# A change to a kernel

A Trainium2 kernel in Tile. Each change is traced through the code before it is run; then its result is given, and at the end why.

## The inputs

From the reference program:

~~~python
D_MODEL = 1024
BATCH = 1
SEQ = 512
DEPTH = 2
GRID_W = 64
CTX_LEN = 256
MIX_WIDTH = 2 * D_MODEL
SSD_WIDTH = D_MODEL
SSD_HEADDIM = 64
SSD_HEADS = SSD_WIDTH // SSD_HEADDIM
SSD_GROUPS = 2
SSD_HPG = SSD_HEADS // SSD_GROUPS
SSD_STATE = 128
SSD_GN = SSD_GROUPS * SSD_STATE
SSD_CONV_DIM = SSD_WIDTH + 2 * SSD_GN
SSD_CONV_K = 5
SSD_CHUNK = 128
GLA_WIDTH = D_MODEL // 2
GLA_HEADS = 4
GLA_DK = GLA_WIDTH // (2 * GLA_HEADS)
GLA_DV = GLA_WIDTH // GLA_HEADS
GLA_RANK = 16
GLA_TAU = 16.0
GLA_CHUNK = 64
S5_WIDTH = D_MODEL // 2
S5_GROUP = 16
S5_GROUPS = S5_WIDTH // S5_GROUP
S5_STATE = 64
IN_SIZES = (SSD_WIDTH, SSD_CONV_DIM, 2 * SSD_HEADS,
            GLA_HEADS * GLA_DK, GLA_HEADS * GLA_DK, GLA_WIDTH, GLA_WIDTH, 2 * GLA_RANK,
            S5_WIDTH, S5_WIDTH)
IN_DIM = sum(IN_SIZES)
EPS = 1e-6
kernel_name = "hymba_style_ssd_gla_s5_prefix_dit"
~~~

The reference program's inputs, by name, type and shape:

~~~text
x: float32 [1, 512, 1024]
c: float32 [1, 1024]
ctx: float32 [1, 256, 1024]
c_ctx: float32 [1024]
norm_w: float32 [2, 1024]
mod_w: float32 [2, 1024, 3072]
mod_b: float32 [2, 3072]
w_in: float32 [2, 1024, 5184]
w_out: float32 [2, 2048, 1024]
ssd_conv_w: float32 [2, 5, 1536]
ssd_conv_b: float32 [2, 1536]
ssd_a_log: float32 [2, 2, 16]
ssd_dt_bias: float32 [2, 2, 16]
ssd_d: float32 [2, 16]
ssd_norm_w: float32 [2, 1024]
gla_w_lr: float32 [2, 2, 16, 256]
gla_b_lr: float32 [2, 2, 256]
gla_norm_w: float32 [2, 128]
s5_lam_re: float32 [2, 2, 32, 64]
s5_lam_im: float32 [2, 2, 32, 64]
s5_log_step: float32 [2, 2, 32]
s5_b_re: float32 [2, 32, 64, 16]
s5_b_im: float32 [2, 32, 64, 16]
s5_c_re: float32 [2, 2, 32, 16, 64]
s5_c_im: float32 [2, 2, 32, 16, 64]
s5_d: float32 [2, 512]
s5_glu_w: float32 [2, 512, 1024]
s5_glu_b: float32 [2, 1024]
final_norm_w: float32 [1024]
~~~

## The kernel

This version passes the check below. Parts that the changes do not touch are left out, as marked.

~~~python
import math
from contextlib import ExitStack
import concourse.bass as bass
import concourse.tile as tile
from concourse import mybir
from concourse._compat import with_exitstack
F32 = mybir.dt.float32
F32R = mybir.dt.float32r
I32 = mybir.dt.int32
U8 = mybir.dt.uint8
BF16 = mybir.dt.bfloat16
AF = mybir.ActivationFunctionType
ALU = mybir.AluOpType
ADD, SUB, MUL, MIN, MAX = ALU.add, ALU.subtract, ALU.mult, ALU.min, ALU.max
D = 1024
LC, LL = 256, 512
NT = LC + LL
EPS = 1e-6
NBLK = 40
BZ, BX, BB, BC, BQ, BK, BV, BGG, BU, BSG = 0, 8, 16, 18, 20, 22, 24, 28, 32, 36
PAR = {}
_n = 0
# ... lines 23 to 27 left out
NPAR = _n
POOL_CONV, POOL_NORM, POOL_FIN = (1,), (3, 5, 7), (0, 2, 4)
STEPS = [(0, 1), (1, 0), (2, 5), (3, 4), (4, 3), (5, 2)]
# ... lines 31 to 46 left out
):
    nc = tc.nc
    V, S, G, PE = nc.vector, nc.scalar, nc.gpsimd, nc.tensor
    dma = nc.sync.dma_start
    cpool = ctx.enter_context(tc.tile_pool(name="cpool", bufs=1))
    sb = ctx.enter_context(tc.tile_pool(name="sb", bufs=1))
    psp = ctx.enter_context(tc.tile_pool(name="psp", bufs=1, space=bass.MemoryType.PSUM))
    dr = ctx.enter_context(tc.tile_pool(name="dr", bufs=1, space=bass.MemoryType.DRAM))
    uid = [0]
    def T(tag, shape, bufs, dt=F32):
        uid[0] += 1
        return sb.tile(shape, dt, tag=tag, bufs=bufs, name=f"{tag}_{uid[0]}")
    def cv(n=NT):
        return T("cv", [128, NT], 3)[:, :n]
    def ev(n=NT):
        return T("ev", [128, 776], 2)[:, :n]
    def cs(n=1024):
        return T("cs", [128, 1024], 3)[:, :n]
    def cuts(t, *ns):
        out, o = [], 0
        for n in ns:
            out.append(t[:, o : o + n])
            o += n
        return out
    def big(tag, dt=F32):
        return T(tag, [128, 6144], 1, dt)
    def bct(dt=F32):
        return T("bc", [128, 2 * NT], 2, dt)
    def m12():
        return T("m12", [128, 3072], 1)
    def ps(n=512, p=128):
        uid[0] += 1
        return psp.tile([128, 512], F32, tag="ps", bufs=3, name=f"ps_{uid[0]}")[:p, :n]
    def pa(n=512, p=128):
        uid[0] += 1
        return psp.tile([128, 512], F32, tag="pa", bufs=2, name=f"pa_{uid[0]}")[:p, :n]
    def pl():
        uid[0] += 1
        return psp.tile([128, 512], F32, tag="pl", bufs=2, name=f"pl_{uid[0]}")
    pc2 = psp.tile([128, 512], F32, name="pc2")
    pcn = [0]
    def pc():
        pcn[0] += 1
        return pc2[:, 256 * (pcn[0] % 2) : 256 * (pcn[0] % 2) + 256]
    def dram(shape, name):
        return dr.tile(shape, F32, name=name)
    def act(out, in_, f, **kw):
        return S.activation(out, in_, f, **kw)
    P_ = cpool.tile([128, NPAR], F32, name="par_sb")
    dma(P_, par)
    def pcol(name, i=0, n=1):
        a = PAR[name][0] + i
        return P_[:, a : a + n]
    ident = cpool.tile([128, 128], F32, name="ident")
    ones = cpool.tile([128, 128], F32, name="ones")
    G.memset(ones, 1.0)
    def tri(name, op, step, cm, n=128, base=0, dt=F32, src=None):
        t = cpool.tile([128, n], dt, name=name)
        G.affine_select(out=t, in_=(ones if src is None else src)[:, :n], compare_op=op, fill=0.0, base=base,
                        pattern=[[step, n]], channel_multiplier=cm)
        return t
    LE = tri("LE", ALU.is_ge, 1, -1)
    GE = tri("GE", ALU.is_ge, -1, 1)
    GT = tri("GT", ALU.is_gt, -1, 1)
    LT = tri("LT", ALU.is_gt, 1, -1)
    V.tensor_tensor(ident, LE, GE, MUL)
    mF = cpool.tile([128, 64], U8, name="mF")
    mB = cpool.tile([128, 64], U8, name="mB")
# ... lines 115 to 122 left out
    sm = cpool.tile([128, NT], U8, name="sm")
    G.memset(sm, 1)
    G.memset(sm.rearrange("p (c t) -> p c t", c=12)[:, :, 0:1], 0)
    i16 = cpool.tile([128, 16], F32, name="i16")
# ... lines 127 to 129 left out
    sc = cpool.tile([128, 8, 32], F32, name="sc")
    G.memset(sc, 0.0)
    cc_ = pcol("cc", 0, 16).rearrange("p (k r) -> p k r", k=8)
    act(sc[:, :, 0:2], cc_, AF.Tanh, scale=0.5)
    V.scalar_tensor_tensor(sc[:, :, 0:2], sc[:, :, 0:2], 1.0, cc_, ADD, MUL)
    V.tensor_scalar(sc[:, :, 0:2], sc[:, :, 0:2], 0.5, None, MUL)
    zD = [dram([1024, NT], f"zD{l}") for l in range(2)]
    ggD = [dram([512, NT], f"ggD{l}") for l in range(2)]
    sgD = [dram([512, NT], f"sgD{l}") for l in range(2)]
    qkD = [dram([512, NT], f"qkD{l}") for l in range(2)]
    vD = [dram([NT, 512], f"vD{l}") for l in range(2)]
    lrD = [dram([32, NT], f"lrD{l}") for l in range(2)]
    acsD = [dram([6, 2, 16, 128], f"acsD{l}") for l in range(2)]
    u5D = [dram([4, 8, 128, 96], f"u5D{l}") for l in range(2)]
    y5D = [dram([4, 8, 128, 96 - 32 * l], f"y5D{l}") for l in range(2)]
    ygD = [dram([512, NT], f"ygD{l}") for l in range(2)]
    hpD = [dram([1024, NT], f"hpD{l}") for l in range(2)]
    h1D = dram([1024, LL], "h1D")
    lpD = [dram([512, 128], f"lpD{l}") for l in range(2)]
    pwD = dram([128, 704], "pwD1")
    blD = dram([8, 128, 1024], "blD1")
    clD = [dram([16, 128, 512], f"clD{l}") for l in range(2)]
    gD = [dram([32, 16, 240], f"gD{l}") for l in range(2)]
    modp = cpool.tile([128, 2, 24, 2], F32, name="modp")
    def mod_cols(l, b0, nb, rows):
        ni = nb // 4
        n = ni * 128
        pm = pa(n)
        for k in range(8):
            for q, w in enumerate(rows(k)):
                PE.matmul(pm[32 * q : 32 * q + 32], sc[:, k, :], w, start=k == 0, stop=k == 7)
        mrow = (cs if b0 == 16 else ev)(n)
        act(mrow, pm, AF.Copy)
        pt = pa(n)
        for i in range(ni):
            PE.transpose(pt[:, i * 128 : (i + 1) * 128], mrow[:, i * 128 : (i + 1) * 128], ident)
        V.tensor_tensor(
            modp[:, l, b0 : b0 + nb, :].rearrange("p (q i) r -> p q i r", q=4),
            pt.rearrange("p (i q r) -> p q i r", i=ni, q=4)[:, :, :, 0:2],
            pcol("mb", 24 * l + b0, nb).rearrange("p (q i) -> p q i", q=4).unsqueeze(3).to_broadcast([128, 4, ni, 2]),
            ADD)
    def mod_scale(l):
        V.scalar_tensor_tensor(
            modp[:, l, 8:16, :], modp[:, l, 8:16, :], 1.0,
            pcol("nw", 8 * l, 8).unsqueeze(2).to_broadcast([128, 8, 2]), ADD, MUL)
    def mod_tiles(l, b0, nb):
        def rows(k):
            src = mod_w[l, 128 * k : 128 * k + 128, 128 * b0 : 128 * (b0 + nb)]
            n, w = nb * 32, nb * 128
            out = []
            step = 1024 // n * n
            for c0 in range(0, w, step):
                t = cs(min(step, w - c0))
                dma(t, src[:, c0 : min(c0 + step, w)])
                out += [t[:, j : j + n] for j in range(0, min(step, w - c0), n)]
            return out
        mod_cols(l, b0, nb, rows)
    pw0, l8_0 = T("s5p", [128, 576], 1), T("l8", [128, 128], 1)
    pw_ = lambda t: t.rearrange("p (k a g) -> p k a g", k=9, a=2)
    def exp_parts(x, n_out, p_out, t):
        V.tensor_scalar(x, x, -87.0, 88.0, MAX, MIN)
        V.tensor_scalar(t, x, 1.4426950408889634, 12582912.0, MUL, ADD)
        V.tensor_scalar(t, t, 12582912.0, None, SUB)
        V.scalar_tensor_tensor(x, t, -0.693359375, x, MUL, ADD)
        V.scalar_tensor_tensor(x, t, 2.12194440054690583e-4, x, MUL, ADD)
        V.tensor_scalar(t, t, 127.0, 8388608.0, ADD, MUL)
        V.tensor_copy(n_out.bitcast(I32), t)
        V.tensor_scalar(p_out, x, 1.0 / 5040, None, MUL)
        for c in (1.0 / 720, 1.0 / 120, 1.0 / 24, 1.0 / 6, 0.5, 1.0):
            V.scalar_tensor_tensor(p_out, p_out, c, x, ADD, MUL)
    def s5_lambda(l, sv, wk, lt, tw, tu, pw, l8):
        dl, n2, p, e1, th, s, c, t, den, kk, cr, ci, lre, lim, lst = (sv[:, 32 * i : 32 * i + 32] for i in range(15))
        dma(sv[:, 384:480], lam[l])
        l8 = l8.rearrange("p (a r) -> p a r", a=2)
        t2 = wk[:, 0:512].rearrange("p (a k g) -> p a k g", a=4, k=4)
        pv = wk[:, 0:512].rearrange("p (k r) -> p k r", k=8)
        pw = pw_(pw)
        V.tensor_copy(t, lst)
        exp_parts(t, n2, p, kk)
# ... lines 209 to 213 left out
        V.tensor_tensor(th, lim, dl, MUL)
        V.tensor_scalar(kk, th, 1.0 / (2 * math.pi), 12582912.0, MUL, ADD)
        V.tensor_scalar(kk, kk, 12582912.0, None, SUB)
        for cst in (6.28125, 1.93500518798828125e-3, 3.0199157663448e-7):
            V.scalar_tensor_tensor(th, kk, -cst, th, MUL, ADD)
# ... lines 219 to 250 left out
        def cmul(a0, n, b):
            xr, xi = pw[:, a0 : a0 + n, 0, :], pw[:, a0 : a0 + n, 1, :]
            br = pw[:, b : b + 1, 0, :].to_broadcast([128, n, 32])
            bi = pw[:, b : b + 1, 1, :].to_broadcast([128, n, 32])
            V.tensor_tensor(t2[:, 0, :n], xr, br, MUL)
            V.tensor_tensor(t2[:, 1, :n], xi, bi, MUL)
            V.tensor_tensor(t2[:, 2, :n], xr, bi, MUL)
            V.tensor_tensor(t2[:, 3, :n], xi, br, MUL)
            V.tensor_tensor(pw[:, a0 + b : a0 + b + n, 0, :], t2[:, 0, :n], t2[:, 1, :n], SUB)
            V.tensor_tensor(pw[:, a0 + b : a0 + b + n, 1, :], t2[:, 2, :n], t2[:, 3, :n], ADD)
        cmul(1, 1, 1)
        cmul(1, 2, 2)
        cmul(1, 4, 4)
        V.tensor_copy(l8[:, 0, :].rearrange("p (a g) -> p a g", a=2),
                      pw[:, 8, 0:1, :].to_broadcast([128, 2, 32]))
        V.tensor_scalar(l8[:, 1, 0:32], pw[:, 8, 1, :], -1.0, None, MUL)
        V.tensor_copy(l8[:, 1, 32:64], pw[:, 8, 1, :])
        for a in range(2):
            dst = pv.rearrange("p k (b a g) -> p k b a g", b=8, a=2)[:, :, :, a]
# ... lines 270 to 273 left out
        for i in range(4):
            PE.transpose(pt[:, 128 * i : 128 * i + 128], pv[:, 2 * i : 2 * i + 2].rearrange("p a b -> p (a b)"), ident)
        act(lt, pt, AF.Copy)
        dma(lpD[l].rearrange("(i r) c -> r i c", i=4), lt.rearrange("p (i c) -> p i c", i=4))
        w9 = tw[:, 0:576].rearrange("p (k a g) -> p k a g", k=9, a=2)
        u9 = tu[:, 0:576].rearrange("p (k a g) -> p k a g", k=9, a=2)
        crb, cib = (x.unsqueeze(1).unsqueeze(1).to_broadcast([128, 9, 2, 32]) for x in (cr, ci))
        V.tensor_tensor(w9, pw, crb, MUL)
        V.tensor_tensor(u9, pw, cib, MUL)
        for h, st in ((slice(0, 64), 1), (slice(64, 128), -1)):
            V.tensor_tensor(pw[h, :, 0, :], w9[h, ::st, 0, :], u9[h, ::st, 1, :], SUB)
            V.tensor_tensor(pw[h, :, 1, :], w9[h, ::st, 1, :], u9[h, ::st, 0, :], ADD)
    def s5_in_map(l, bi, lp, bb, tb, bl):
        dma(bb, bass.AP(tensor=s5b.tensor, offset=s5b[l, bi].offset, ap=[[0, 8], [512, 16], [1, 512]]))
        dma(lp, bass.AP(tensor=lpD[l].tensor, offset=lpD[l][8 * bi].offset, ap=[[8192, 8], [0, 16], [1, 1024]]))
        bb = bb.rearrange("p (a g x) -> p a g x", a=2, g=4)
        lp4, bl4 = (a.rearrange("p (a g d x) -> p a g d x", a=2, g=4, d=2) for a in (lp, bl))
        tb4 = tb.rearrange("p (g d x) -> p g d x", g=4, d=2)
        for o in range(2):
            b0, b1 = (bb[:, a if o == 0 else 1 - a].unsqueeze(2).to_broadcast([128, 4, 2, 64]) for a in range(2))
            V.tensor_tensor(bl4[:, o], lp4[:, 0], b0, MUL)
            V.tensor_tensor(tb4, lp4[:, 1], b1, MUL)
            blo = bl[:, 512 * o : 512 * o + 512]
            V.tensor_tensor(blo, blo, tb, SUB if o == 0 else ADD)
    def s5_out_map(l, bi, pw, buf):
        gs = 2 * bi
        w5, tmp, cb, cn = cuts(buf, 576, 288, 128, 32)
        gt = tmp[:, 0:240]
        dma(cb, s5cb[l, bi])
        b0 = cb[:, 64:128].rearrange("p (a x) -> p a x", a=2)
        w54 = w5.rearrange("p (a g k h) -> p a g k h", a=2, g=2, k=9)
        t54 = tmp.rearrange("p (g k h) -> p g k h", g=2, k=9)
        G.tensor_scalar(cn, cb[:, 0:32], -1.0, None, MUL)
        shp = [128, 2, 9, 16]
        pr, pi = (pw[:, :, a, gs : gs + 2].rearrange("p k g -> p g k").unsqueeze(3).to_broadcast(shp) for a in range(2))
        cr, ci, cm = (x.rearrange("p (g h) -> p g h", g=2).unsqueeze(2).to_broadcast(shp)
                      for x in (cb[:, 0:32], cb[:, 32:64], cn))
        G.tensor_tensor(w54[:, 0], pr, cr, MUL)
        G.tensor_tensor(t54, pi, ci, MUL)
        G.tensor_tensor(w54[:, 0], w54[:, 0], t54, SUB)
        G.tensor_tensor(w54[:, 1], pi, cm, MUL)
        G.tensor_tensor(t54, pr, ci, MUL)
        G.tensor_tensor(w54[:, 1], w54[:, 1], t54, SUB)
        for d in range(2):
            h = slice(64 * d, 64 * d + 64)
            dma(clD[l][bi][h].rearrange("p (g x) -> p g x", g=4),
                w5[h].rearrange("p (g k h) -> p g k h", g=4, k=9)[:, :, 1 - d : 9 - d, :].rearrange("p g k h -> p g (k h)"))
        pk = [pa(128), pa(128)]
        for gg in range(2):
            for d in range(2):
                for a in range(2):
                    PE.matmul(pk[d][32 * gg : 32 * gg + 32],
                              b0[64 * d : 64 * d + 64, a, :],
                              w54[64 * d : 64 * d + 64, a, gg, d : 8 + d, :].rearrange("p k h -> p (k h)"),
                              start=a == 0, stop=a == 1)
        act(gt[0:64, 112:240], pk[0][0:64], AF.Copy)
        act(gt[0:64, 0:112], pk[1][0:64, 0:112], AF.Copy)
        V.tensor_tensor(gt[0:64, 112:128], gt[0:64, 112:128], pk[1][0:64, 112:128], ADD)
        V.scalar_tensor_tensor(gt[0:64, 112:128], i16[0:64], pcol("sd", 16 * l + bi)[0:64],
                               gt[0:64, 112:128], MUL, ADD)
        dma(gD[l][gs], gt[0:16])
        dma(gD[l][gs + 1], gt[48:64])
    wcount = [0]
    def wsplit(src, n=1024, eng=None):
        wr = T("wr", [128, 1024], 2)[:, :n]
        dma(wr, src)
        wh, wl = (T(t, [128, 1024], 2, F32R)[:, :n] for t in ("wh", "wl"))
        act(wh, wr, AF.Copy)
        wcount[0] += 1
        (eng or (V if wcount[0] % 3 == 0 else G)).tensor_tensor(wl, wr, wh.bitcast(F32), SUB)
        return wh, wl
    def split(hi, lo, x, eng):
        act(hi, x, AF.Copy)
        eng.tensor_tensor(lo, x, hi.bitcast(F32), SUB)
    PASSES = ((0, 0), (0, 1), (1, 0))
    def rsqrt_rows(x):
        act(x, x, AF.Ln)
        act(x, x, AF.Exp, scale=-0.5)
    def add_square(acc, sq, x, eng):
        n = x.shape[1]
        if acc is None:
            acc = ev(n)
            act(acc, x, AF.Square)
        else:
            act(sq, x, AF.Square)
            eng.tensor_tensor(acc, acc, sq, ADD)
        return acc
    def norm_in(l, hx, wk):
        rstd = wk[:, 0:NT]
        buf = [wk[:, NT * i : NT * i + NT] for i in range(1, wk.shape[1] // NT)] + ([cv(NT)] if l else [])
        u, lows = [], []
        if l == 0:
            for k in range(8):
                for r, (a, b) in enumerate(((0, LC), (LC, NT))):
                    x, sc_ = hx[:, k, a:b], modp[:, l, 8 + k, r : r + 1]
                    if k in POOL_NORM:
                        act(x, x, AF.Copy, scale=sc_)
                    else:
                        V.scalar_tensor_tensor(x, x, sc_, rstd[:, a:b], MUL, MUL)
                if k in POOL_NORM:
                    G.tensor_tensor(hx[:, k], hx[:, k], rstd, MUL)
        for k in range(8):
            if l == 0:
                x = hx[:, k]
            else:
                x = buf[k % len(buf)]
                V.scalar_tensor_tensor(x[:, 0:LC], hx[:, k, 0:LC], modp[:, l, 8 + k, 0:1], rstd[:, 0:LC], MUL, MUL)
                pm = lambda a: a.rearrange("p (r c) -> p c r", r=8)
                V.scalar_tensor_tensor(x[:, LC:NT].rearrange("p (c r) -> p c r", r=8), pm(hx[:, k, LC:NT]),
                                       modp[:, l, 8 + k, 1:2], pm(rstd[:, LC:NT]), MUL, MUL)
            ut = T("hl", [128, 2, NT], 8, F32R)
            for r, (a, b) in enumerate(((0, LC), (LC, NT))):
                sh = modp[:, l, k, r : r + 1]
                act(ut[:, 0, a:b], x[:, a:b], AF.Identity, bias=sh)
                lows.append((ut[:, 1, a:b], x[:, a:b], sh, ut[:, 0, a:b].bitcast(F32), ADD, SUB))
            u.append(ut)
            if l == 0 or k == 7:
                while lows:
                    V.scalar_tensor_tensor(*lows.pop(0))
        return u
    def layer(l, u):
        last = l == 1
# ... lines 396 to 398 left out
        def proj(blocks, m=128, ctx_too=True, src=None, early=False):
            w = wsplit(src if src is not None else wblk[l, blocks], 8 * m)
            p_l, p_c = pl(), pc() if ctx_too else None
            seq = [(k, wi, ui) for k in range(8) for wi, ui in PASSES]
            if early:
                seq.sort(key=lambda a: a[2])
            for n, (k, wi, ui) in enumerate(seq):
                st, sp = n == 0, n == 23
                lhs = w[wi][:, k * m : (k + 1) * m]
                PE.matmul(p_l[:m], lhs, u[k][:, ui, LC:NT], start=st, stop=sp)
                if ctx_too:
                    PE.matmul(p_c[:m], lhs, u[k][:, ui, 0:LC], start=st, stop=sp)
            return p_c, p_l
        def spill(blocks, dst, t0):
            p_c, p_l = proj(blocks, ctx_too=t0 == 0)
            e_ = ev()
            if t0 == 0:
                act(e_[:, 0:LC], p_c, AF.Copy)
            act(e_[:, LC:NT], p_l, AF.Copy)
            dma(dst[:, t0:NT], e_[:, t0:NT])
        def spill_gate(blocks, dst):
            p_c, p_l = proj(blocks, ctx_too=not last)
            e_ = ev()
            for p, (a, b) in zip((p_c, p_l)[-len(cols):], cols):
                act(e_[:, a:b], p, AF.Tanh, scale=0.5)
                V.scalar_tensor_tensor(e_[:, a:b], e_[:, a:b], 1.0, p, ADD, MUL)
            dma(dst[:, t0:NT], e_[:, t0:NT])
# ... lines 426 to 454 left out
        v6 = lambda a: a.rearrange("p (c h) -> p c h", c=6)
        V.scalar_tensor_tensor(v6(da), v6(dtt), -1.0, ea.unsqueeze(1).to_broadcast([128, 6, 32]), MUL, MUL)
        daf, dab = v6(da)[:, :, 0:16], v6(da)[:, :, 16:32]
        pq = px(384)
# ... lines 459 to 461 left out
        PE.matmul(pb, ones, da, start=True, stop=True)
        act(naf, pq[:, 0:96], AF.Copy, scale=-1.0)
        V.tensor_copy(rb, pq[:, 96:192])
        act(wf.rearrange("p a b -> p (a b)"), pq[:, 192:384], AF.Exp)
# ... lines 466 to 468 left out
        for d in range(2):
            rows = (dl_, r1)[d][:16]
            for c0_, cn in ((0, 4), (4, 2)):
                pr = px(cn * 128, 16)
                for c in range(cn):
                    cc = c0_ + c
                    PE.matmul(pr[:, 128 * c : 128 * c + 128], v6(da)[:, cc, 16 * d : 16 * d + 16], (LE, GE)[d],
                              start=True, stop=True)
                act(rows[:, 128 * c0_ : 128 * (c0_ + cn)], pr, AF.Copy)
            dma(acsD[l][:, d].rearrange("c h l -> h c l"), rows.rearrange("h (c l) -> h c l", c=6))
        wa = wa0 if not last else big("bA")
        if not last:
            sv, wk, lt, tw, tu, pwl = cuts(wa, 480, 512, 512, 576, 576, 704)
            s5_lambda(1, sv, wk, lt, tw, tu, pwl[:, 0:576], pwl[:, 576:704])
            dma(pwD, pwl)
            for bi in range(8):
                lp = wa[:, 1024 * (bi % 2) : 1024 * (bi % 2) + 1024]
                bb, tb, bl = cuts(wa[:, 2048:4096], 512, 512, 1024)
                s5_in_map(1, bi, lp, bb, tb, bl)
                dma(blD[bi], bl)
        for i in range(4):
            p_c, p_l = proj(BU + i, early=last and i == 0)
            e_ = ev()
            for p, c0, c1 in ((p_c, 0, 32), (p_l, 32, 96)):
                act(e_.rearrange("p (j c) -> p j c", j=8)[:, ::-1, c0:c1], p.rearrange("p (c j) -> p j c", j=8), AF.Copy)
            dma(u5D[l][i].rearrange("j p c -> p j c"), e_.rearrange("p (j c) -> p j c", j=8))
        ugs = []
        for i in range(2):
            t = bct().rearrange("p (b x) -> p b x", b=2)
            for b in range(2):
                dma(t[:, b], u5D[l][2 * i + b].rearrange("j (h g) c -> (j h) (g c)", h=16))
            ugs.append(t.rearrange("p b (g c) -> p (b g) c", g=8))
        ug = lambda g: ugs[g // 16][:, g % 16]
        if not last:
            for bi in range(16):
                s5_out_map(0, bi, pw_(pw0), cs())
        st = T("xy", [128, 8, NT], 1).rearrange("p a t -> p (a t)").rearrange("p (i r g) -> p i r g", i=96, r=2)
        for bi in range(16):
            if bi % 2 == 0:
                blt = bls[bi // 2] if not last else wa[:, 4096 + 1024 * (bi // 2 % 2) : 5120 + 1024 * (bi // 2 % 2)]
                if last:
                    dma(blt, blD[bi // 2])
            bl = blt.rearrange("p (a g x) -> p a g x", a=2, g=4)[:, :, 2 * (bi % 2) : 2 * (bi % 2) + 2, :]
            pst = (px, ps)[bi % 2](384)
            for gg in range(2):
                for a in range(2):
                    o = (gg * 2 + a) * 96
                    PE.matmul(pst[:, o : o + 96], bl[:, a, gg, :], ug(2 * bi + gg), start=True, stop=True)
            pv = pst.rearrange("p (g r i) -> p i r g", g=2, r=2)
            gsl = slice(2 * bi, 2 * bi + 2)
            act(st[0:64, :, :, gsl], pv[0:64], AF.Copy)
            V.tensor_copy(st[64:128, 0:32, :, gsl], pv[64:128, 31::-1])
            V.tensor_copy(st[64:128, 32:96, :, gsl], pv[64:128, 95:31:-1])
        l8t = l8_0
        if last:
            l8t = T("l8", [128, 128], 1)
            dma(l8t, pwD[:, 576:704])
        pt8 = cs().rearrange("p (k a r) -> p k a r", k=8, a=2)
        V.tensor_copy(pt8[:, 0], l8t.rearrange("p (a r) -> p a r", a=2))
        hn = big("bA")
        tm = hn[:, 2048:2304].rearrange("p (b k g) -> p b k g", b=2, k=4)
        for n in (1, 2, 4):
            for o, op, x, y in ((0, SUB, 0, 1), (1, ADD, 1, 0)):
                re, im = pt8[:, 0:n, 0, 0:32], pt8[:, 0:n, 1, 32:64]
                br, bi = (pt8[:, n - 1 : n, i, 32 * i : 32 * i + 32].to_broadcast([128, n, 32]) for i in range(2))
                G.tensor_tensor(tm[:, 0, :n], re, br if o == 0 else bi, MUL)
                G.tensor_tensor(tm[:, 1, :n], im, bi if o == 0 else br, MUL)
# ... lines 536 to 540 left out
        def carry(k, dst, src):
            n = dst.shape[1]
            lr, li = (pt8[:, k, i].rearrange("p (r g) -> p r g", r=2).unsqueeze(1).to_broadcast([128, n, 2, 32])
                      for i in range(2))
            V.tensor_tensor(tr[:, 0, :n], lr, src, MUL)
            V.tensor_tensor(tr[:, 1, :n], li, src[:, :, ::-1], MUL)
            V.tensor_tensor(dst, dst, tr[:, 0, :n], ADD)
            V.tensor_tensor(dst, dst, tr[:, 1, :n], ADD)
# ... lines 549 to 555 left out
        hn = hn.rearrange("p (r g c) -> p r c g", r=2, g=32)
        if not last:
            G.memset(hn[lo_, :, 0], 0.0)
            G.memset(hn[hi_, :, 31], 0.0)
        for rr in range(2):
            if not last:
                act(hn[lo_, rr, 1:32], st[lo_, 0:31, rr], AF.Copy)
                act(hn[hi_, rr, 0:31], st[hi_, 30::-1, rr], AF.Copy)
            act(hn[lo_, rr, 32:96], st[lo_, 31:95, rr], AF.Copy)
            act(hn[hi_, rr, 32:96], st[hi_, 94:30:-1, rr], AF.Copy)
        hn = hn.rearrange("p r c g -> p r g c")
        if not last:
            pw1 = T("s5p", [128, 576], 1)
            dma(pw1, pwD[:, 0:576])
        c0 = 32 if last else 0
        ncx = 96 - c0
        y5 = hn[:, 0, :, c0:96]
        for b4 in range(8):
            py = pa(4 * ncx)
            for sbt in range(2):
                bi = 2 * b4 + sbt
                cl, tt = cuts(cs(768), 512, 256)
                dma(cl, clD[l][bi])
                cl = cl.rearrange("p (a g x) -> p a g x", a=2, g=2)
# ... lines 580 to 582 left out
                for gg in range(2):
                    g = 2 * bi + gg
                    o = py[:, (2 * sbt + gg) * ncx : (2 * sbt + gg + 1) * ncx]
                    PE.matmul(o, tt[:, gg * 128 : gg * 128 + 128], ug(g)[:, c0:96], start=True, stop=False)
                    PE.matmul(o, cl[:, 0, gg, :], hn[:, 0, g, c0:96], start=False, stop=False)
                    PE.matmul(o, cl[:, 1, gg, :], hn[:, 1, g, c0:96], start=False, stop=True)
            act(y5[:, 4 * b4 : 4 * b4 + 4, :], py.rearrange("p (g c) -> p g c", g=4), AF.Gelu_apprx_tanh)
            if b4 % 2:
                dma(y5D[l][b4 // 2].rearrange("t (h g) c -> (t h) g c", h=16), y5[:, 4 * b4 - 4 : 4 * b4 + 4, :])
        if not last:
            for bi in range(16):
                s5_out_map(1, bi, pw_(pw1), cs())
        for i in range(4):
            spill(BQ + i, qkD[l][128 * i : 128 * i + 128], t0 if i < 2 else 0)
        for hb in range(2):
            ws = [wsplit(wblk[l, BV + 2 * hb + i]) for i in range(2)]
            for c in range(6):
                if c % 3 == 0:
                    e_ = ev()
                p = pl()[:, 0:256]
                n = 0
# ... lines 604 to 609 left out
                if c % 3 == 2:
                    dma(vD[l][128 * c - 256 : 128 * c + 128, 256 * hb : 256 * hb + 256].rearrange("(c p) v -> p c v", c=3),
                        e_.rearrange("p (c v) -> p c v", c=3))
        g4 = m12()
        gh = [g4[:, NT * i : NT * i + NT] for i in range(4)]
        wk = big("bB")
        sl = [wk[:, NT * i : NT * i + NT] for i in range(8)]
        lr = sl[4][0:32]
        dma(lr, lrD[l])
# ... lines 619 to 622 left out
        for hd in range(4):
            bias = pcol("blr", 4 * l + hd)
            for a, b in ((0, LC), (LC, NT)):
                pg = ps(b - a)
                PE.matmul(pg, wl_[:, hd, :], lr[:, a:b], start=True, stop=True)
                act(sl[hd][:, a:b], pg, AF.Abs, bias=bias)
                V.tensor_scalar(gh[hd][:, a:b], pg, bias, 0.0, ADD, MIN)
        t4 = wk[:, 0:3072]
        act(t4, t4, AF.Exp, scale=-1.0)
        act(t4, t4, AF.Ln, bias=1.0)
        V.tensor_tensor(g4, g4, t4, SUB)
        v12 = lambda a: a.rearrange("p (c t) -> p c t", c=12)
        vt = sl[3].rearrange("p (c t) -> p c t", c=6)
# ... lines 636 to 640 left out
        for hd in range(4):
# ... lines 642 to 662 left out
            for c0_, cn in groups:
                pt = ps(cn * 128)
                for c in range(cn):
                    cc = c0_ + c
                    PE.transpose(pt[:, 128 * c : 128 * c + 128], tmp[:, 128 * cc : 128 * cc + 128], ident)
                act(kdT[:, 128 * c0_ : 128 * (c0_ + cn)], pt, AF.Copy)
            G.memset(sp[lo_, 0, :], 0.0)
            G.memset(sp[hi_, 3, :], 0.0)
            for gi, (c0_, cn) in enumerate(groups):
                pu = [ps(cn * 128), ps(cn * 128)]
                for c in range(cn):
                    for hf in range(2):
                        hs_ = slice(64 * hf, 64 * hf + 64)
# ... lines 676 to 678 left out
                for i in range(4 * gi, 4 + 7 * gi):
                    V.scalar_tensor_tensor(sp[lo_, i + 1, :], sp[lo_, i, :], dcs[lo_, i : i + 1], upd(lo_, i), MUL, ADD)
                    a, b = bo[i], bo[i + 1]
                    V.scalar_tensor_tensor(sp[hi_, b, :], sp[hi_, a, :], dcs[hi_, a : a + 1], upd(hi_, a), MUL, ADD)
            for c0_, cn in groups[1:] if last else groups:
                for r, (mask, dst) in enumerate(((mF, af_), (mB, ab_))):
                    pt = ps(cn * 64)
                    rs = slice(64 * r, 64 * r + 64)
                    for c in range(cn):
                        for hf in range(2):
                            tk = slice(128 * (c0_ + c) + 64 * hf, 128 * (c0_ + c) + 64 * hf + 64)
                            PE.matmul(pt[64 * hf : 64 * hf + 64, 64 * c : 64 * c + 64], k[rs, tk], q[rs, tk],
                                      start=True, stop=True)
                    V.copy_predicated(dst[:, c0_ : c0_ + cn, :], mask.unsqueeze(1).to_broadcast([128, cn, 64]),
                                      pt.rearrange("p (c t) -> p c t", c=cn))
                for hf in range(2):
                    hs_ = slice(64 * hf, 64 * hf + 64)
                    G.tensor_tensor(asum[hs_, c0_ : c0_ + cn, 64 * hf : 64 * hf + 64], af_[hs_, c0_ : c0_ + cn, :],
                                    ab_[hs_, c0_ : c0_ + cn, :], ADD)
                po = ps(cn * 128)
                for c in range(cn):
                    cc = c0_ + c
                    PE.matmul(po[:, 128 * c : 128 * c + 128], vt[:, cc, :], asum[:, cc, :], start=True, stop=False)
                    for hf in range(2):
                        ch = 2 * cc + hf
                        PE.matmul(po[:, 128 * c + 64 * hf : 128 * c + 64 * hf + 64], sp[:, ch, :],
                                  q[:, 64 * ch : 64 * ch + 64], start=False, stop=hf == 1)
                act(b_[:, 128 * c0_ : 128 * (c0_ + cn)], po, AF.Copy)
        if not last:
            mod_tiles(0, 16, 8)
        for i in range(4):
            spill_gate(BSG + i, sgD[l][128 * i : 128 * i + 128])
        for i in range(4):
            spill_gate(BGG + i, ggD[l][128 * i : 128 * i + 128])
        for hd in range(4):
            act(sl[hd][:, t0:NT], gh[hd][:, t0:NT], AF.Square)
            for a, b in cols:
                pr = ps(b - a)
                PE.matmul(pr, ones, sl[hd][:, a:b], start=True, stop=True)
                V.tensor_scalar(sl[4 + hd][:, a:b], pr, 1.0 / 128, EPS, MUL, ADD)
        rs4, o4 = (a.rearrange("p (h t) -> p h t", h=4)[:, :, t0:NT] for a in (wk[:, 4 * NT : 8 * NT], g4))
        rsqrt_rows(rs4)
        V.scalar_tensor_tensor(o4, o4, pcol("gnw", l), rs4, MUL, MUL)
        gg = wk[:, 0:3072].rearrange("p (h t) -> p h t", h=4)[:, :, t0:NT]
        dma(gg, ggD[l].rearrange("(h p) t -> p h t", h=4)[:, :, t0:NT])
        G.tensor_tensor(o4, o4, gg, MUL)
# ... lines 725 to 727 left out
        def conv_tile(ti):
            both = not last or ti < 10
            p_c, p_l = proj(BX + ti, ctx_too=both)
            raw = ev(776)
            if ti in (8, 9):
                bcs.append(bct().rearrange("p (a t) -> p a t", a=2))
            dst = xy[:, ti, :] if ti < 8 else bcs[ti % 2][:, ti // 10, :]
            w0 = 60 * l + 5 * ti
            for p, (a, b), o in ((p_c, (0, LC), 0), (p_l, (LC, NT), 260))[0 if both else 1 :]:
# ... lines 737 to 741 left out
                eng = G if ti in POOL_CONV else V
                eng.tensor_scalar(ac, raw[:, o : o + n], pcol("cw", w0), pcol("cb", 12 * l + ti), MUL, ADD)
                for k in range(1, 5):
                    if ti in POOL_CONV:
                        t = cs(n)
                        act(t, raw[:, o + k : o + k + n], AF.Copy, scale=pcol("cw", w0 + k))
                        G.tensor_tensor(ac, ac, t, ADD)
# ... lines 749 to 800 left out
            def within():
                py = ps()
                for h in range(8):
                    PE.matmul(py[64 * (h % 2) : 64 * (h % 2) + 64, 128 * (h // 2) : 128 * (h // 2) + 128],
                              xtok(c)[:, 64 * h : 64 * h + 64], rf[:, h // 2 + 4 * (h % 2), :], start=True, stop=True)
                V.tensor_tensor(y_at(c), y_at(c), py.rearrange("p (t x) -> p t x", t=4), ADD)
# ... lines 807 to 834 left out
        def ssd_norm(g):
            acc = None
            for t in range(4):
                ti = 4 * g + t
                zt = cs(NT)[:, t0:NT]
                dma(zt, zD[l][128 * ti : 128 * ti + 128, t0:NT])
                ya = xy[:, ti, t0:NT]
                V.tensor_tensor(ya, ya, zt, MUL)
                acc = add_square(acc, zt, ya, G if t < 3 else V)
            rs = ev(NT)
            for a, b in cols:
                pr = ps(b - a)
                PE.matmul(pr, ones, acc[:, a - t0 : b - t0], start=True, stop=True)
                V.tensor_scalar(rs[:, a:b], pr, 1.0 / 512, 4 * EPS, MUL, ADD)
            rsqrt_rows(rs[:, t0:NT])
            dst = big(("bA", "bB")[g], F32R).rearrange("p (k a t) -> p k a t", k=4, a=2)
            dst = [dst[:, t, :, t0:NT] for t in range(4)]
            for t in range(4):
                ti = 4 * g + t
                ya = xy[:, ti, t0:NT]
                V.scalar_tensor_tensor(ya, ya, pcol("snw", 8 * l + ti), rs[:, t0:NT], MUL, MUL)
                split(dst[t][:, 0], dst[t][:, 1], ya, G if t % 2 else V)
            return dst
# ... lines 858 to 875 left out
        def hl():
            return T("hl", [128, 2, NT], 8, F32R)
# ... lines 878 to 886 left out
        for m in range(4):
# ... lines 888 to 911 left out
            split(hi, lo, s3, G)
            ys5.append(t)
        for k in range(4):
            a = cv(NT)
            dma(a[:, t0:NT], ygD[l][128 * k : 128 * k + 128, t0:NT])
            t = hl()
            split(t[:, 0, t0:NT], t[:, 1, t0:NT], a[:, t0:NT], V)
            ygl.append(t)
        def out_part(m, k0, rhs, order):
            nk = len(rhs)
            w = wsplit(wout[l, m, k0 // 8, :, 128 * (k0 % 8) : 128 * (k0 % 8) + 128 * nk], 128 * nk)
            p_l, p_c = pl(), None if last else pc()
            n = 0
            for kk in order:
                for wi, ui in PASSES:
                    lhs = w[wi][:, kk * 128 : kk * 128 + 128]
                    st, sp = n == 0, n == 3 * nk - 1
                    PE.matmul(p_l, lhs, rhs[kk][:, ui, LC - t0 : NT - t0], start=st, stop=sp)
                    if not last:
                        PE.matmul(p_c, lhs, rhs[kk][:, ui, 0:LC], start=st, stop=sp)
                    n += 1
            return p_c, p_l
        def residual(dst, h, m, p_c, p_l):
            gt = lambda r: modp[:, l, 16 + m, r : r + 1]
            if last:
                V.scalar_tensor_tensor(dst[:, LC:NT].rearrange("p (r c) -> p r c", r=8),
                                       p_l.rearrange("p (c r) -> p r c", r=8), gt(1),
                                       h[:, LC:NT].rearrange("p (r c) -> p r c", r=8), MUL, ADD)
            else:
                V.scalar_tensor_tensor(dst[:, 0:LC], p_c, gt(0), h[:, 0:LC], MUL, ADD)
                V.scalar_tensor_tensor(dst[:, LC:NT], p_l, gt(1), h[:, LC:NT], MUL, ADD)
        def spilled_part(src, k0, rhs, order):
            for m in range(8):
                p_c, p_l = out_part(m, k0, rhs, order)
                ho = cv(NT)
                dma(ho[:, t0:NT], src[128 * m : 128 * m + 128])
                residual(ho, ho, m, p_c, p_l)
                dma(hpD[l][128 * m : 128 * m + 128, t0:NT], ho[:, t0:NT])
        yss = ssd_norm(0) + ssd_norm(1)
        spilled_part(h1D if last else hT, 8, [a[:, :, t0:NT] for a in ygl + ys5], (4, 5, 6, 7, 0, 1, 2, 3))
        if not last:
            for b0 in (8, 0):
                def rows(k):
                    t = T("hl", [128, 2 * NT], 8)[:, 0:1024]
                    dma(t, mod_w[1, 128 * k : 128 * k + 128, 128 * b0 : 128 * b0 + 1024])
                    return [t[:, j : j + 256] for j in range(0, 1024, 256)]
                mod_cols(1, b0, 8, rows)
            mod_scale(1)
        hx2 = T("xy", [128, 8, NT], 1)
        acc = None
        for m in range(8):
            p_c, p_l = out_part(m, 0, yss, range(len(yss)))
            ho = cv(NT)
            dma(ho[:, t0:NT], hpD[l][128 * m : 128 * m + 128, t0:NT])
            residual(hx2[:, m], ho, m, p_c, p_l)
            if not last:
                dma(h1D[128 * m : 128 * m + 128], hx2[:, m, LC:NT])
            sq = ho[:, t0:NT]
            if m < 7:
                acc = add_square(acc, sq, hx2[:, m, t0:NT], G)
            else:
                act(sq, hx2[:, m, t0:NT], AF.Square)
            if last and m in POOL_FIN:
                act(hx2[:, m, LC:NT], hx2[:, m, LC:NT], AF.Copy, scale=pcol("fnw", m))
            if m == 6:
                act(ho[:, 0:1] if last else T("l8", [128, 128], 1)[:, 0:1], acc[:, 0:1], AF.Ln, scale=0.0, bias=1.0)
        return hx2, (acc, sq)
    hx = T("xy", [128, 8, NT], 1)
    for i in range(4):
        dma(hx[:, 2 * i : 2 * i + 2], hT[256 * i : 256 * i + 256].rearrange("(k p) t -> p k t", p=128))
    nrm = T("m12", [128, 3072], 1)
    buf = [nrm[:, NT * i : NT * i + NT] for i in range(4)]
    acc = None
    for k in range(8):
        acc = add_square(acc, buf[1 + k % 3], hx[:, k, :], (V, G)[k % 2])
    for a, b in ((0, LC), (LC, NT)):
        pr = ps(b - a)
        PE.matmul(pr, ones, acc[:, a:b], start=True, stop=True)
        V.tensor_scalar(nrm[:, a:b], pr, 1.0 / D, EPS, MUL, ADD)
    rsqrt_rows(buf[0])
    s5_lambda(0, cs(), cs(), cs(512), cs(), cs(), pw0, l8_0)
    tA, tB = big("bA"), big("bB")
    tH = [T("hl", [128, 2 * NT], 8) for _ in range(4)]
    def mod_part(b0, nb, parts):
        slots = []
        w = 128 * nb
        for t, k0, n in parts:
            dma(t.rearrange("p (k f) -> p k f", k=n),
                mod_w[0, 128 * k0 : 128 * (k0 + n), 128 * b0 : 128 * b0 + w].rearrange("(k p) f -> p k f", p=128))
            slots += [t[:, w * k : w * k + w] for k in range(n)]
        mod_cols(0, b0, nb, lambda k: [slots[k][:, w // 4 * q : w // 4 * q + w // 4] for q in range(4)])
    mod_part(8, 8, ((tA[:, 0:3072], 0, 3), (tA[:, 3072:6144], 3, 3), (tH[0][:, 0:1024], 6, 1), (tH[1][:, 0:1024], 7, 1)))
    mod_scale(0)
    mod_part(0, 4, ((tB[:, 0:2048], 0, 4), (tB[:, 2048:4096], 4, 4)))
    mod_part(4, 4, ((tB[:, 4096:6144], 0, 4), (tH[2][:, 0:1024], 4, 2), (tH[3][:, 0:1024], 6, 2)))
    u = norm_in(0, hx, nrm)
    t = [bct(), bct()]
    wa0, wb0 = big("bA"), big("bB")
    bls = [wb0[:, 1024 * i : 1024 * i + 1024] for i in range(6)] + [wa0[:, 4096 + 1024 * i : 5120 + 1024 * i] for i in range(2)]
    lps, bbs = [a[:, 0:1024] for a in t], [a[:, 1024:1536] for a in t]
    for bi in range(8):
        s5_in_map(0, bi, lps[bi % 2], bbs[bi % 2], wa0[:, 3360:3872], bls[bi])
    hx, acc = layer(0, u)
    mod_tiles(1, 16, 8)
    nrm = big("bA")
    for a, b in ((0, LC), (LC, NT)):
        pr = ps(b - a)
        PE.matmul(pr, ones, acc[0][:, a:b], start=True, stop=False)
        PE.matmul(pr, ones, acc[1][:, a:b], start=False, stop=True)
        V.tensor_scalar(nrm[:, a:b], pr, 1.0 / D, EPS, MUL, ADD)
    rsqrt_rows(nrm[:, 0:NT])
    u = norm_in(1, hx, nrm)
    hx, acc = layer(1, u)
    pr = pa()
    PE.matmul(pr, ones, acc[0], start=True, stop=False)
    PE.matmul(pr, ones, acc[1], start=False, stop=True)
    rstd = ev(512)
    V.tensor_scalar(rstd, pr, 1.0 / D, EPS, MUL, ADD)
    rsqrt_rows(rstd)
    for k in range(8):
        o = hx[:, k, LC:NT]
        if k in POOL_FIN:
# ... lines 1034 to 1037 left out
def lay_out(np, x, c, ctx, c_ctx, norm_w, mod_w, mod_b, w_in, w_out, ssd_conv_w, ssd_conv_b, ssd_a_log,
            ssd_dt_bias, ssd_d, ssd_norm_w, gla_w_lr, gla_b_lr, gla_norm_w, s5_lam_re, s5_lam_im, s5_log_step,
            s5_b_re, s5_b_im, s5_c_re, s5_c_im, s5_d, s5_glu_w, s5_glu_b, final_norm_w):
    tiles = lambda a, n: a.reshape(-1, n, 128).transpose(2, 0, 1).reshape(128, -1)
    par = np.zeros((128, NPAR), np.float32)
    def put(name, a):
        lo, hi = PAR[name]
        par[: a.shape[0], lo:hi] = a
    put("nw", tiles(norm_w, 8))
    put("mb", tiles(mod_b, 24))
    put("cw", ssd_conv_w.reshape(2, 5, 12, 128).transpose(3, 0, 2, 1).reshape(128, -1))
    put("cb", tiles(ssd_conv_b, 12))
    put("dsk", tiles(np.repeat(ssd_d, 64, axis=1), 8))
    put("snw", tiles(ssd_norm_w, 8))
# ... lines 1052 to 1067 left out
    cuts = np.cumsum([0, 1024, 1536, 32, 256, 256, 512, 512, 32, 512, 512])
# ... lines 1069 to 1071 left out
    wm = np.concatenate([sec[i] for i in (0, 1, 3, 4, 5, 6, 8, 9)], axis=2)
# ... lines 1073 to 1087 left out
def kernel(**inputs):
# ... lines 1089 to 1094 left out
    for name, a in laid.items():
        a = _np.ascontiguousarray(a)
        arrays[f"in_{name}"] = a
        args.append(nc.dram_tensor(f"in_{name}", a.shape, mybir.dt.from_np(a.dtype), kind="ExternalInput").ap())
    args.append(nc.dram_tensor("out_T", (D, LL), F32, kind="ExternalOutput").ap())
# ... lines 1100 to 1104 left out
~~~

## The check

Each version is built for the chip and then run in the instruction-level simulator with its race detector on. The run must end, and the outputs must be finite and agree with the reference within bounds. A version can fail by a data race, a semaphore race, a deadlock, NaN or inf, wrong values, a read of memory that it has not written, or a refusal by the build. The simulator fills memory that was never written with NaN and refuses most reads of bytes that still belong to an earlier tile. Tile gives a tile its slot at its first write; tiles of one tag take their slots in the order in which the code first writes them, while other ready work may be reordered; a deadlock over slots is found when the kernel is built.

## Change 1, to the kernel above

~~~diff
--- before.py
+++ after.py
@@ -146,8 +146,8 @@
     hpD = [dram([1024, NT], f"hpD{l}") for l in range(2)]
     h1D = dram([1024, LL], "h1D")
     lpD = [dram([512, 128], f"lpD{l}") for l in range(2)]
+    blD = dram([8, 128, 1024], "blD1")
     pwD = dram([128, 704], "pwD1")
-    blD = dram([8, 128, 1024], "blD1")
     clD = [dram([16, 128, 512], f"clD{l}") for l in range(2)]
     gD = [dram([32, 16, 240], f"gD{l}") for l in range(2)]
     modp = cpool.tile([128, 2, 24, 2], F32, name="modp")
@@ -295,30 +295,33 @@
             V.tensor_tensor(tb4, lp4[:, 1], b1, MUL)
             blo = bl[:, 512 * o : 512 * o + 512]
             V.tensor_tensor(blo, blo, tb, SUB if o == 0 else ADD)
+    def s5_in_home():
+        wa, wb = big("bA"), big("bB")
+        return wa, [wb[:, 1024 * i : 1024 * i + 1024] for i in range(6)] + [wa[:, 1024 * i : 1024 * i + 1024] for i in range(2)]
     def s5_out_map(l, bi, pw, buf):
         gs = 2 * bi
-        w5, tmp, cb, cn = cuts(buf, 576, 288, 128, 32)
+        w5, tmp, cb = cuts(buf, 576, 288, 128)
         gt = tmp[:, 0:240]
         dma(cb, s5cb[l, bi])
         b0 = cb[:, 64:128].rearrange("p (a x) -> p a x", a=2)
         w54 = w5.rearrange("p (a g k h) -> p a g k h", a=2, g=2, k=9)
         t54 = tmp.rearrange("p (g k h) -> p g k h", g=2, k=9)
-        G.tensor_scalar(cn, cb[:, 0:32], -1.0, None, MUL)
         shp = [128, 2, 9, 16]
         pr, pi = (pw[:, :, a, gs : gs + 2].rearrange("p k g -> p g k").unsqueeze(3).to_broadcast(shp) for a in range(2))
-        cr, ci, cm = (x.rearrange("p (g h) -> p g h", g=2).unsqueeze(2).to_broadcast(shp)
-                      for x in (cb[:, 0:32], cb[:, 32:64], cn))
-        G.tensor_tensor(w54[:, 0], pr, cr, MUL)
-        G.tensor_tensor(t54, pi, ci, MUL)
-        G.tensor_tensor(w54[:, 0], w54[:, 0], t54, SUB)
-        G.tensor_tensor(w54[:, 1], pi, cm, MUL)
-        G.tensor_tensor(t54, pr, ci, MUL)
-        G.tensor_tensor(w54[:, 1], w54[:, 1], t54, SUB)
+        cr, ci = (x.rearrange("p (g h) -> p g h", g=2).unsqueeze(2).to_broadcast(shp)
+                  for x in (cb[:, 0:32], cb[:, 32:64]))
+        V.tensor_tensor(w54[:, 0], pr, cr, MUL)
+        V.tensor_tensor(t54, pi, ci, MUL)
+        V.tensor_tensor(w54[:, 0], w54[:, 0], t54, SUB)
+        V.tensor_tensor(w54[:, 1], pi, cr, MUL)
+        V.tensor_tensor(t54, pr, ci, MUL)
+        V.scalar_tensor_tensor(w5[:, 288:576], w5[:, 288:576], -1.0, tmp, MUL, SUB)
         for d in range(2):
             h = slice(64 * d, 64 * d + 64)
             dma(clD[l][bi][h].rearrange("p (g x) -> p g x", g=4),
                 w5[h].rearrange("p (g k h) -> p g k h", g=4, k=9)[:, :, 1 - d : 9 - d, :].rearrange("p g k h -> p g (k h)"))
-        pk = [pa(128), pa(128)]
+        pk = pa(256)
+        pk = [pk[:, 0:128], pk[:, 128:256]]
         for gg in range(2):
             for d in range(2):
                 for a in range(2):
@@ -476,16 +479,10 @@
                               start=True, stop=True)
                 act(rows[:, 128 * c0_ : 128 * (c0_ + cn)], pr, AF.Copy)
             dma(acsD[l][:, d].rearrange("c h l -> h c l"), rows.rearrange("h (c l) -> h c l", c=6))
-        wa = wa0 if not last else big("bA")
         if not last:
-            sv, wk, lt, tw, tu, pwl = cuts(wa, 480, 512, 512, 576, 576, 704)
+            sv, wk, lt, tw, tu, pwl = cuts(wa0[:, 2560:], 480, 512, 512, 576, 576, 704)
             s5_lambda(1, sv, wk, lt, tw, tu, pwl[:, 0:576], pwl[:, 576:704])
             dma(pwD, pwl)
-            for bi in range(8):
-                lp = wa[:, 1024 * (bi % 2) : 1024 * (bi % 2) + 1024]
-                bb, tb, bl = cuts(wa[:, 2048:4096], 512, 512, 1024)
-                s5_in_map(1, bi, lp, bb, tb, bl)
-                dma(blD[bi], bl)
         for i in range(4):
             p_c, p_l = proj(BU + i, early=last and i == 0)
             e_ = ev()
@@ -504,11 +501,7 @@
                 s5_out_map(0, bi, pw_(pw0), cs())
         st = T("xy", [128, 8, NT], 1).rearrange("p a t -> p (a t)").rearrange("p (i r g) -> p i r g", i=96, r=2)
         for bi in range(16):
-            if bi % 2 == 0:
-                blt = bls[bi // 2] if not last else wa[:, 4096 + 1024 * (bi // 2 % 2) : 5120 + 1024 * (bi // 2 % 2)]
-                if last:
-                    dma(blt, blD[bi // 2])
-            bl = blt.rearrange("p (a g x) -> p a g x", a=2, g=4)[:, :, 2 * (bi % 2) : 2 * (bi % 2) + 2, :]
+            bl = bls[bi // 2].rearrange("p (a g x) -> p a g x", a=2, g=4)[:, :, 2 * (bi % 2) : 2 * (bi % 2) + 2, :]
             pst = (px, ps)[bi % 2](384)
             for gg in range(2):
                 for a in range(2):
@@ -564,9 +557,6 @@
             act(hn[lo_, rr, 32:96], st[lo_, 31:95, rr], AF.Copy)
             act(hn[hi_, rr, 32:96], st[hi_, 94:30:-1, rr], AF.Copy)
         hn = hn.rearrange("p r c g -> p r g c")
-        if not last:
-            pw1 = T("s5p", [128, 576], 1)
-            dma(pw1, pwD[:, 0:576])
         c0 = 32 if last else 0
         ncx = 96 - c0
         y5 = hn[:, 0, :, c0:96]
@@ -590,6 +580,8 @@
             if b4 % 2:
                 dma(y5D[l][b4 // 2].rearrange("t (h g) c -> (t h) g c", h=16), y5[:, 4 * b4 - 4 : 4 * b4 + 4, :])
         if not last:
+            pw1 = T("s5p", [128, 576], 1)
+            dma(pw1, pwD[:, 0:576])
             for bi in range(16):
                 s5_out_map(1, bi, pw_(pw1), cs())
         for i in range(4):
@@ -941,12 +933,18 @@
                 V.scalar_tensor_tensor(dst[:, 0:LC], p_c, gt(0), h[:, 0:LC], MUL, ADD)
                 V.scalar_tensor_tensor(dst[:, LC:NT], p_l, gt(1), h[:, LC:NT], MUL, ADD)
         def spilled_part(src, k0, rhs, order):
+            if not last:
+                t, wm = [bct(), bct()], m12()
             for m in range(8):
                 p_c, p_l = out_part(m, k0, rhs, order)
                 ho = cv(NT)
                 dma(ho[:, t0:NT], src[128 * m : 128 * m + 128])
                 residual(ho, ho, m, p_c, p_l)
                 dma(hpD[l][128 * m : 128 * m + 128, t0:NT], ho[:, t0:NT])
+                if not last:
+                    bl = wm[:, 1024 * (m % 2) : 1024 * (m % 2) + 1024]
+                    s5_in_map(1, m, t[m % 2][:, 0:1024], t[m % 2][:, 1024:1536], wm[:, 2048:2560], bl)
+                    dma(blD[m], bl)
         yss = ssd_norm(0) + ssd_norm(1)
         spilled_part(h1D if last else hT, 8, [a[:, :, t0:NT] for a in ygl + ys5], (4, 5, 6, 7, 0, 1, 2, 3))
         if not last:
@@ -974,7 +972,7 @@
             if last and m in POOL_FIN:
                 act(hx2[:, m, LC:NT], hx2[:, m, LC:NT], AF.Copy, scale=pcol("fnw", m))
             if m == 6:
-                act(ho[:, 0:1] if last else T("l8", [128, 128], 1)[:, 0:1], acc[:, 0:1], AF.Ln, scale=0.0, bias=1.0)
+                act(ho[:, 0:1], acc[:, 0:1], AF.Ln, scale=0.0, bias=1.0)
         return hx2, (acc, sq)
     hx = T("xy", [128, 8, NT], 1)
     for i in range(4):
@@ -1006,11 +1004,9 @@
     mod_part(4, 4, ((tB[:, 4096:6144], 0, 4), (tH[2][:, 0:1024], 4, 2), (tH[3][:, 0:1024], 6, 2)))
     u = norm_in(0, hx, nrm)
     t = [bct(), bct()]
-    wa0, wb0 = big("bA"), big("bB")
-    bls = [wb0[:, 1024 * i : 1024 * i + 1024] for i in range(6)] + [wa0[:, 4096 + 1024 * i : 5120 + 1024 * i] for i in range(2)]
-    lps, bbs = [a[:, 0:1024] for a in t], [a[:, 1024:1536] for a in t]
+    wa0, bls = s5_in_home()
     for bi in range(8):
-        s5_in_map(0, bi, lps[bi % 2], bbs[bi % 2], wa0[:, 3360:3872], bls[bi])
+        s5_in_map(0, bi, t[bi % 2][:, 0:1024], t[bi % 2][:, 1024:1536], wa0[:, 2048:2560], bls[bi])
     hx, acc = layer(0, u)
     mod_tiles(1, 16, 8)
     nrm = big("bA")
@@ -1021,6 +1017,9 @@
         V.tensor_scalar(nrm[:, a:b], pr, 1.0 / D, EPS, MUL, ADD)
     rsqrt_rows(nrm[:, 0:NT])
     u = norm_in(1, hx, nrm)
+    _, bls = s5_in_home()
+    for bi in range(8):
+        dma(bls[bi], blD[bi])
     hx, acc = layer(1, u)
     pr = pa()
     PE.matmul(pr, ones, acc[0], start=True, stop=False)
~~~

### Trace

1. The hunks, in order.
- a. `blD` is declared before `pwD`; DRAM names and shapes are unchanged.
- b. New `s5_in_home`: one `bA` and one `bB` tile; `bls` is `wb` columns 0:6144 plus `wa` columns 0:2048.
- c. `s5_out_map` drops `cn` and moves six products from GpSimd to VectorE, the last as `scalar_tensor_tensor`.
- d. `pk` goes from two `pa(128)` tiles to two column halves of one `pa(256)` tile.
- e. `s5_lambda(1, ...)` works in `wa0[:, 2560:]`; the layer-1 `s5_in_map` loop and layer 1's own `big("bA")` are removed.
- f. The state loop reads `bls[bi // 2]` in both layers; the `blD` loads are removed from it.
- g. `pw1` (tag `s5p`) and its load move to after the `b4` loop.
- h. `spilled_part` in layer 0 takes two `bc` tiles and one `m12` tile, runs `s5_in_map(1, m, ...)` and stores `blD[m]`.
- i. The `m == 6` Ln writes `ho[:, 0:1]` in both layers.
- j. Layer-0 setup uses `s5_in_home` with scratch `wa0[:, 2048:2560]`.
- k. Before layer 1, a new `s5_in_home` is loaded from `blD`.

2. Hunk a. Only the order of two DRAM allocations changes; both are reached by name.

3. Hunks b, e, j: do the regions of `wa0` overlap? `bls[6]` is 0:1024, `bls[7]` is 1024:2048, and scratch `tb` is 2048:2560. The cuts sum to 480+512+512+576+576+704 = 3360 and occupy 2560:5920, inside 6144. The regions are disjoint. `bls[0..7]` are written by `s5_in_map(0, ...)` before `layer(0, u)` reads them.

4. Hunk c, values. The old imaginary part was pi·(−cr) − pr·ci. The new code writes pi·cr to `w54[:, 1]`, then computes (w·−1.0) − tmp. `w54[:, 1]` is columns 288:576 in (g k h) order and `tmp` is 288 columns in the same order, so the result is the same. The cuts sum to 992 of the 1024 columns of `cs()`. All operands are SBUF, start at partition 0 and have at most three free dims. VectorE already takes four-dim broadcasts in `s5_in_map`, where `b0` is `[128, 4, 2, 64]`, and the new shape `[128, 2, 9, 16]` has the same rank.

5. Hunk d, the bank. `pa` allocates `[128, 512]` fp32, which is 2 KiB per partition, one bank. `pk[0]` (bytes 0:512) and `pk[1]` (bytes 512:1024) now lie in that one bank. The loop for any `bi`:
- gg=0, d=0, a=0,1: operands `b0[0:64]` and `w54[0:64]`, output partitions 0:32, columns 0:128.
- gg=0, d=1, a=0,1: operands on partitions 64:128, output partitions 0:32, columns 128:256.
- gg=1 repeats both on output partitions 32:64.

6. Does a `start=True` spoil an open group? The Trainium skill, "PSUM — Partial Sum Buffer", says the first matmul of a group clears the written-bits, not the data, of the whole bank on the quadrants it writes. The d=0 group ends at a=1 (`stop=a == 1`) before d=1 starts, and no later matmul adds to columns 0:128 of that quadrant. gg=1 writes quadrant 1. The accumulation is intact if the matmuls run one after another.

7. Are the d=0 and d=1 matmuls separated in time? The Trainium skill, "TensorE: Matmul & The Clock Gate", says the row tile position follows the operands' start partition, and that matmuls in distinct row groups run concurrently, a few nanoseconds apart. d=0 sits at row 0 and d=1 at row 64, both with K=64 and the same column tile. The PSUM page says different row tiles may not access one bank at the same time, that software must synchronise them, and that two such writes into one bank and quadrant raise a collision. In-order start and completion does not remove the overlap. The d=1, a=0 matmul directly follows the d=0, a=1 matmul on TensorE and needs no result of it. Tile gives two TensorE instructions queue order only, and its remedy across row tiles is a separate PSUM tile per row tile. The removed line `pk = [pa(128), pa(128)]` was that separation. The code adds no wait in its place. This is a bank conflict in quadrant 0, repeated in quadrant 1, first met at `s5_out_map(0, 0, ...)` in layer 0, and it recurs in all 32 calls.

8. The readers of `pk`. `act(..., pk[0][0:64])`, `act(..., pk[1][0:64, 0:112])` and the VectorE add from `pk[1][0:64, 112:128]` now share a bank with the matmuls. These are pairs of different engines within one tile, which Tile serialises by bank. All bytes read, partitions 0:64 and columns 0:256, were written in step 5.

9. Hunks f and k. `bls` is a name of the enclosing function and is rebound before `layer(1, u)`. `blD[0..7]` is stored in layer 0's `spilled_part` for m=0..7, and each `bls[bi]` is loaded whole. For bi=15 the loop reads `bls[7]`, `wa` columns 1024:2048. Tag `bA` order: `nrm`, then the new `wa`, then `hn = big("bA")`. The new `wa` waits for `norm_in(1, ...)` to finish reading `nrm`, and `hn` waits for the state matmuls. The new `wb` waits for the `yss` tile of `ssd_norm(1)`, last read by `out_part` in layer 0. No printed line closes a cycle. Lines 426 to 454 and `ssd_prep` are left out.

10. Hunk g. `s5p` has one slot. `pw0` is last read by `s5_out_map(0, 15, ...)`, earlier in the code, and `pwD` was stored after `s5_lambda(1, ...)`. The later load only delays `pw1`.

11. Hunk h. For m=0: `bl` is `wm` 0:1024 and `t[0]`; m=1: 1024:2048 and `t[1]`; m=7: 1024:2048 again. Scratch is 2048:2560 of 3072; `bb` is 1024:1536 of a 1536-column `bc` tile. Reuse of `bl` after `dma(blD[m], bl)` is a write after read inside one tile, which Tile orders. `lpD[1]` is read through a hand-built access pattern on the same tensor, written much earlier in layer 0. Can the new `m12` tile get its slot? An earlier holder is `g4`; `ygl` is filled from `ygD`, in DRAM. The last readers of `g4` and `bcs` lie in lines left out.

12. Hunk i. At m=6, `sq = ho[:, t0:NT]` with t0=0 in layer 0 includes column 0. `add_square` has GpSimd read `sq` into `acc`, and the Ln reads `acc[:, 0:1]`, so it follows that add. The returned `sq` belongs to m=7's own `cv` tile. Writing ln(1)=0 there changes no value that is read later.

13. Weighing. The arithmetic, region layout and slot orders close on printed lines. The one fault is step 7: two row tiles write one PSUM bank and quadrant back to back with no semaphore between them, on every schedule that issues them in code order. The remaining doubt is whether the builder refuses this pattern first or a slot cycle hides in omitted lines; neither follows from the printed code. The forecast is a data race by PSUM bank conflict in the first `s5_out_map` call.

Verdict before the run: it fails with a data race (chance of passing: 14 in 100).

### Result

The version failed with a data race.

~~~text
PsumBankConflict: PSUM bank conflict (core 0): PE WRITE(pa_79_1040) and the earlier PE WRITE(pa_79_1040) both use PSUM bank 4, partitions 0-31, and nothing orders them: the earlier instruction is PE instruction #375 and engine PE is only synchronized with PE instructions through #326. PSUM collision: two Tensor Engine matmuls from different row tiles (stationary operands at SBUF partitions 0 and 64, tiling mode 64x32) write the same PSUM bank quadrant (partitions 0-31 and 0-31) without ordering. The PE array runs different row tiles of one tiling mode concurrently; on trn2 this is NRT error 1004 (PSUM_COLLISION) at 4 or more fp32 columns per matmul and silently wrong sums at 1-2 columns.
Prior Instruction I-1042 :  PE Matmult out=[dt.float32@pa_79_1040_set:[[512, 32], [1, 128]]] in=[dt.float32@cs_78_1030_set+288:[[1024, 64], [1, 128]], dt.float32@cs_78_1030_set+960:[[1024, 64], [1, 32]]] start_tensor_calc=False stop_tensor_calc=True tile_size=(64, 32) tile_position=(0, 0) 
Current Instruction I-1043 :  PE Matmult out=[dt.float32@pa_79_1040_set+128:[[512, 32], [1, 128]]] in=[dt.float32@cs_78_1030_set+65552:[[1024, 64], [1, 128]], dt.float32@cs_78_1030_set+66464:[[1024, 64], [1, 32]]] start_tensor_calc=True stop_tensor_calc=False tile_size=(64, 32) tile_position=(64, 0) 
~~~

## Trying a fix

Step 7 found this fault. Tile pa_79_1040 is the joined `pk`: I-1042 is d=0, a=1 at tile_position (0, 0), I-1043 is d=1, a=0 at (64, 0), and both write bank 4, partitions 0-31. The repair gives each row tile its own bank.

~~~diff
--- before.py
+++ after.py
@@ -321,6 +321,5 @@
             dma(clD[l][bi][h].rearrange("p (g x) -> p g x", g=4),
                 w5[h].rearrange("p (g k h) -> p g k h", g=4, k=9)[:, :, 1 - d : 9 - d, :].rearrange("p g k h -> p g (k h)"))
-        pk = pa(256)
-        pk = [pk[:, 0:128], pk[:, 128:256]]
+        pk = [pa(128), pa(128)]
         for gg in range(2):
             for d in range(2):
~~~

Each of d=0 and d=1 now writes a separate live PSUM tile, hence a separate bank, in all 32 calls. Two `pa` slots hold the pair, and the bank total is unchanged. Every reader still finds its data at columns 0:128 of its tile. The failing build met no slot cycle, and the second `pa` tile waits only for readers of earlier ones. A fault later in layer 0 or in layer 1 could still have been hidden, but the traced regions and lifetimes agree. Chance of passing: 88 in 100.

The patched version passed the check.

The pass confirms that a tile per row tile removes the collision, and that no second fault was hidden behind it; the patched version was not run on a chip. The patch cures the fault. It gives up only the merge of `pk` into one `pa(256)` tile and keeps the rest of the change, whose hunks no run tested alone.

## Why change 1 failed

The deciding rule is in the Trainium skill, "PSUM — Partial Sum Buffer": matmuls in different row tiles may not write one bank and quadrant at the same time, and software has to keep them apart. Before the change, two live tiles of tag `pa` gave each row tile its own bank.

A chip would be harmed (not run): with 128 fp32 columns per matmul, page and message both give error 1004.

The trace in hindsight. The forecast was right, and step 7 decided it. Step 1c miscounts: of the six instructions moved to VectorE, four are products, one is a subtraction, and the last negates and subtracts. Step 9 names `ssd_prep`, which occurs in no printed line. Neither bears on the fault. The first result settles step 13's two doubts: the builder accepted the pattern and found no slot cycle. That run stopped at the race, so it left open the values argued in steps 3, 4, 6 and 9 to 12. The patched version keeps the lines behind these steps, apart from the shared bank of step 6, and passed. That bears them out as a whole and not hunk by hunk; no completed run tested the accumulation in one shared bank that step 6 argues. Steps 9 and 11 rested partly on left-out lines and said so. The repeats in quadrant 1 and in later calls were never run in the failing form.

To carry over. When a change merges two PSUM tiles into column ranges of one tile, check the start partitions of the operands of the matmuls that write each range. If they differ (here 0 and 64) while the tiling mode, the PSUM bank and the output quadrant are the same, the matmuls need separate banks, a wait or an explicit drain.
